# A change to a kernel

A Trainium2 kernel in raw Bass. Each change is traced through the code before it is run; then its result is given, and at the end why.

## The inputs

From the reference program:

~~~python
D_MODEL = 1024
BATCH = 1
SEQ = 256
DEPTH = 2
CHUNK = 64
N_MIXERS = 2
N_ATTN_LAYERS = (DEPTH + 1) // 2
N_REC_LAYERS = DEPTH // 2
N_HEADS = 16
HEAD_DIM = D_MODEL // N_HEADS
LEFT_CHUNKS = 8
BAND_CHUNKS = LEFT_CHUNKS + 1
BAND = BAND_CHUNKS * CHUNK
MAX_REL_DIST = 128
N_REL = 2 * MAX_REL_DIST + 1
NEG_INF = -1e30
D_RNN = D_MODEL
N_RG_BLOCKS = 8
RG_BLOCK = D_RNN // N_RG_BLOCKS
CONV_WIDTH = 4
RG_C = 8.0
D_FF = 4 * D_MODEL
RMS_EPS = 1e-6
DEPTH_2 = 1
HEAD_DIM_2 = 64
ATTN_WIDTH = D_MODEL // 2
N_ATTN_HEADS = ATTN_WIDTH // HEAD_DIM_2
N_KV_HEADS = 2
KV_WIDTH = N_KV_HEADS * HEAD_DIM_2
WINDOW = 128
BLOCK = 128
ROPE_THETA = 500000.0
ROTARY_DIM = HEAD_DIM_2 // 4
POOL_WINDOWS = (2, 4, 8, 16)
N_POOL_GROUPS = len(POOL_WINDOWS)
POOL_WIDTH = D_MODEL // 2
POOL_GROUP_WIDTH = POOL_WIDTH // N_POOL_GROUPS
MIX_WIDTH = ATTN_WIDTH + POOL_WIDTH
IN_WIDTH = ATTN_WIDTH + 2 * KV_WIDTH + POOL_WIDTH
D_FF_2 = 2816
EPS = 1e-6
_drawn_inputs = setup_inputs
def setup_inputs(seed=0):
    out = dict(first_inputs(seed))
    for name, value in second_inputs(seed + 1).items():
        if name != "x":
            out[name + "_2"] = value
    return out
def setup_inputs(seed=0):
    import zlib
    import numpy as np
    out = dict(_drawn_inputs(seed))
    spreads = {}
    factors = {'rec_b_ga': 28.226,
     'rec_b_gx': 8.0,
     'rec_b_o': 4.418,
     'sink_logits_2': 30.501,
     'ffn2_norm_2': 3.067}
    for name, (base, spread) in spreads.items():
        noise = np.random.default_rng([zlib.crc32(name.encode()), seed]).standard_normal(out[name].shape)
        drawn = base * np.exp(spread * noise) if base else spread * noise
        out[name] = jnp.asarray(drawn.astype(out[name].dtype))
    for name, factor in factors.items():
        out[name] = (out[name] * factor).astype(out[name].dtype)
    return out
~~~

## The kernel

This version passes the check below. Parts that the changes do not touch are left out, as marked.

~~~python
from dataclasses import dataclass, field
import numpy as np
import concourse.bass as bass
from concourse import mybir
F32 = mybir.dt.float32
F32R = mybir.dt.float32r
BF16 = mybir.dt.bfloat16
ACT = mybir.ActivationFunctionType
ALU = mybir.AluOpType
P = 128
S = 256
T = S // P
D = 1024
KB = D // P
# ... lines 15 to 28 left out
RING = 3
RAW = 6
LOOK = RING - 1
HALF = D // 2
VECTORS = [("norm_mix0", 8), ("norm_mlp0", 8), ("norm_mix1", 8), ("norm_mlp1", 8), ("norm_final", 8),
# ... lines 34 to 39 stand in the diff
    n0: int
    nu: int
    pairs: int
    g0: int
    @property
    def each(self):
        return self.nu + 1
# ... lines 47 to 52 stand in the diff
        return self.n0 + self.each * (p + 2) - 2 if p < self.pairs - 1 else self.n0 + self.each * self.pairs - 1
N_V, N_QK, N_WO = 0, 4, 12
FM0 = Ffn(M0, 16, 1, 16, 0)
N_REC, N_RO = 48, 56
FM1 = Ffn(M1, 60, 1, 16, 16)
FF1 = Ffn(F1, 92, 2, 11, 32)
N_MIX, N_OUT = 125, 130
FF2 = Ffn(F2, 134, 2, 11, 43)
TOTAL = 167
G_NU2 = 32
def bcast(ap, *dims):
    return bass.AP(tensor=ap.tensor, offset=ap.offset, ap=[list(ap.ap[0])] + [list(d) for d in dims])
def pair(ap):
    return ap.rearrange("p (b s) -> p b s", b=2)
def r32(ap):
    return ap.bitcast(F32)
def build(nc, A, out):
    def sb(name, shape, dt=F32):
        return nc.alloc_sbuf_tensor(name, shape, dt)[tuple(slice(None) for _ in shape)]
    raw = [sb(f"raw{i}", [P, PIECE]) for i in range(RAW)]
# ... lines 73 to 79 stand in the diff
    zeros = sb("zeros", [P, P], BF16)
# ... lines 81 to 86 stand in the diff
    cols = sb("cols", [P, ncols])
    extra = sb("extra", [P, 4 * KB])
    gate_w = sb("gate_w", [P, 2, KB, P])
    pool_w = sb("pool_w", [P, PG, P])
    tiny = sb("tiny", [P, 6, 4])
    sink = sb("sink", [P, HEADS_2])
    vbuf = sb("v", [P, T, D])
    work_bytes = 47 * 1024
    work = nc.alloc_sbuf_tensor("work", [P, work_bytes // 4], F32)
    bank = [nc.alloc_psum_tensor(f"bank{i}", [P, 512], F32)[:, :] for i in range(8)]
    acc = [[bank[0], bank[1]], [bank[2], bank[3]]]
    def at(kib, *shape):
        n, o = int(np.prod(shape)), int(kib * 256)
        assert (o + n) * 4 <= work_bytes, (kib, shape)
        v = work[:, o:o + n]
        if len(shape) == 1:
            return v
        names = "abcd"[:len(shape)]
        return v.rearrange(f"p ({' '.join(names)}) -> p {' '.join(names)}", **dict(zip(names, shape)))
# ... lines 106 to 112 left out
    sem = nc.alloc_semaphore
    landed = [sem(f"landed{i}") for i in range(RAW)]
    hi_done, lo_done, used = sem("hi_done"), sem("lo_done"), sem("used")
    x_in = [sem(f"x_in{t}") for t in range(T)]
    vec_in = [sem(f"vec_in{g}") for g in range(2)]
    in_rel, in_bias, in_gate_a, in_gate_x, in_pool_w, in_sink, in_b_o, in_norm_final, in_norm_last, \
        in_rope, in_mats, in_mask2, in_pool_m = (sem(f"in_{n}") for n in (
            "rel", "bias", "gate_a", "gate_x", "pool_w", "sink", "b_o", "norm_final", "norm_last", "rope", "mats",
            "mask2", "pool_m"))
    er_out, out_done = sem("er_out"), sem("out_done")
    consts = sem("consts")
    vec_turned, cols_done = sem("vec_turned"), sem("cols_done")
    acc_done, h_added, ss_done = sem("acc_done"), sem("h_added"), sem("ss_done")
    turned, xhi_done, xlo_done = sem("turned"), sem("xhi_done"), sem("xlo_done")
    ss_both, var_done, rstd_done, diag_done, spread_done, rms_done = (sem(n) for n in (
# ... lines 128 to 135 stand in the diff
    conv_pad, x_left, y_left, conv_first, conv_tap, gates_done, r_done, ig_done, nt_done, bx_done = (sem(n) for n in (
        "conv_pad", "x_left", "y_left", "conv_first", "conv_tap", "gates_done", "r_done", "ig_done", "nt_done",
        "bx_done"))
    a_done, sq_done, m_done, mult_done, b_dve, b_pool, hs_done, y_done, o_done, xT_read, h_bo = (sem(n) for n in (
        "a_done", "sq_done", "m_done", "mult_done", "b_dve", "b_pool", "hs_done", "y_done", "o_done", "xT_read",
        "h_bo"))
    mix_left, pc_closed, pc_left, pool_d, d_left, k_rot, v_turned, v2_done = (sem(n) for n in (
        "mix_left", "pc_closed", "pc_left", "pool_d", "d_left", "k_rot", "v_turned", "v2_done"))
    kc_done, k2_done, qcos_done, q_rot, qsin_done, q2_done, pool_y = (sem(n) for n in (
        "kc_done", "k2_done", "qcos_done", "q_rot", "qsin_done", "q2_done", "pool_y"))
    last_h, last_ss, last_sum, last_var, last_root, last_r, last_hn, last_left, last_right = (sem(n) for n in (
# ... lines 147 to 171 left out
    assert len(pieces) == TOTAL
    vec_rows = at(0, 2, P)
    VEC_ROWS = [P, ncols - P]
# ... lines 175 to 187 stand in the diff
    er_dram = nc.dram_tensor("er_scratch", [N_HEADS, ER], F32, kind="Internal").ap()
    BP = S + CONV - 1
    xb, xc, rr, nt = at(4, KB, BP), at(13, KB, S), at(21, KB, S), at(29, KB, S)
    ig, sq = [at(37 + i, S) for i in range(2)], [at(39 + i, S) for i in range(2)]
    bo = at(41, D)
    nf = at(8, D)
    q2, k2, v2 = at(24, 4, S), at(28, 4, S), vbuf[:, :, 0:P]
    cs_t, mats, mask2 = at(18, 2, S), at(20, 5, P), at(32, T, S)
    pcT, dT, pool_m = at(4, T, 4 * P), at(8, PG, S), at(36, T, PG, S)
    kv = at(12, 2 * S)
# ... lines 198 to 203 left out
    class Heads:
        def __init__(self, name, pairs, widths, q, k, v, masks, pt, pp, sinks):
# ... lines 206 to 210 left out
            self.qkhi, self.qklo, self.s, self.tm, self.nm, self.ex, self.tr, self.pt0, self.pt1, self.pv, self.rc, \
                self.oo = (sem(f"{name}_{k}") for k in ("qkhi", "qklo", "s", "tm", "nm", "ex", "tr", "pt0", "pt1",
                                                       "pv", "rc", "o"))
            if sinks:
                self.sd, self.es, self.sa = (sem(f"{name}_{k}") for k in ("sd", "es", "sa"))
# ... lines 216 to 220 left out
        def cut(self, t):
# ... lines 222 to 228 left out
    def rms_pair():
        return bcast(rms, [0, 2], [1, S])
# ... lines 231 to 234 left out
    def sync(e):
        for t in range(T):
            e.dma_start(h[:, t, :], A["x"][t * P:(t + 1) * P, :]).then_inc(x_in[t], 16)
        for n, src in enumerate(pieces):
            if n >= RAW:
                e.wait_ge(lo_done, n - RAW + 1)
            dst = raw[n % RAW].rearrange("p (k c) -> p k c", k=src.shape[1])
            e.dma_start(dst, src).then_inc(landed[n % RAW], 16)
        for t in range(T):
            for half, ready in enumerate((last_left, last_right)):
                here = slice(half * HALF, (half + 1) * HALF)
                e.wait_ge(ready, t + 1)
                e.dma_start(out[t * P:(t + 1) * P, here], res[:, t, here]).then_inc(out_done, 16)
# ... lines 248 to 250 left out
    def scalar(e):
        def hi(n):
            e.wait_ge(landed[n % RAW], 16 * (n // RAW + 1))
            if n >= RING:
                e.wait_ge(used, n - RING + 1)
            e.activation(w_hi[n % RING], raw[n % RAW], ACT.Copy).then_inc(hi_done, 1)
# ... lines 257 to 260 left out
        def square(j, half, t):
            if j:
                e.wait_ge(h_added, 4 * (j - 1) + 2 * half + t + 1)
            else:
                e.wait_ge(x_in[t], 16)
            i = 2 * half + t
            e.activation(junk[:, i, :], h[:, t, half * HALF:(half + 1) * HALF], ACT.Square,
                         accum_out=ssq[:, i:i + 1]).then_inc(ss_done, 1)
        def turn(j, later):
# ... lines 270 to 272 left out
                x_hi(j, k)
            hi(later)
            for t in range(T):
# ... lines 276 to 293 stand in the diff
                e.activation(at(4 * t, D), h[:, t, :], ACT.Square, accum_out=ssq2[:, t:t + 1]).then_inc(hn_ss, 1)
        def feed_forward(f):
            hi(f.n0 + LOOK)
            if f.nu == 2:
                hi(f.n0 + 1 + LOOK)
                if f.j == F1:
# ... lines 300 to 313 left out
        def split_qk(a, j):
            for x, xh in ((a.q, qk_home(j)[0][0]), (a.k, qk_home(j)[0][1])):
                if j >= 2:
                    e.wait_ge(a.s, 2 * j - 2)
                e.activation(xh, x[:, j, :], ACT.Copy).then_inc(a.qkhi, 1)
# ... lines 319 to 329 left out
        def copy_turned(a, j):
# ... lines 331 to 334 left out
            e.activation(a.pt[1][:, 0:n], bank[7][:, 0:n], ACT.Copy).then_inc(a.pt1, 1)
        def heads_to_xT(slot, dst, k):
            e.wait_ge(oT_turned, k + 1)
            e.activation(xT_hi[:, 2 * slot:2 * slot + 2, :], pair(dst), ACT.Copy).then_inc(mix_hi, 1)
# ... lines 339 to 346 left out
        for k in range(4, KB):
            x_hi(L0, k)
        hi(1)
        for half in range(2):
            for t in range(T):
                square(L0, half, t)
        e.wait_ge(sp_step, 2)
        e.activation(sp[2], sp[1], ACT.Exp).then_inc(sp_exp, 1)
        for n in (2, 3, 4):
# ... lines 356 to 362 stand in the diff
                e.activation(vbuf[:, t, half * 512:(half + 1) * 512], acc[t][half], ACT.Copy,
                             scale=rstd[:, t:t + 1]).then_inc(v_done, 1)
        hi(5)
# ... lines 366 to 394 left out
        def gates(n):
            dst = bank[n % 4]
# ... lines 397 to 438 left out
        def pc_leave(t):
            if t == 0:
                e.wait_ge(pc_closed, 1)
            else:
                e.wait_ge(used, N_MIX + 4)
            e.activation(pcT[:, t, :], pc_bank[t], ACT.Copy, scale=rstd[:, t:t + 1]).then_inc(pc_left, 1)
        def d_leave(p):
            e.wait_ge(pool_d, p + 1)
            e.activation(dT[:, 2 * p:2 * p + 2, :], pair(d_bank[p]), ACT.Copy).then_inc(d_left, 1)
        def pool_split(p, homes):
            e.wait_ge(pool_y, 2 * p + 2)
            if p:
                e.wait_ge(used, N_MIX + 5)
            for i in range(2):
                e.activation(homes[i], y_bank[p][:, i * S:(i + 1) * S], ACT.Copy,
# ... lines 454 to 457 left out
        for t in range(T):
            e.activation(v2[:, t, :], bank[7][:, t * P:(t + 1) * P], ACT.Copy).then_inc(v2_done, 1)
        hi(N_MIX + 4)
        e.wait_ge(q2_done, 1)
        split_qk(a2, 0)
# ... lines 463 to 469 stand in the diff
        exps(a2, 1)
        hi(N_OUT + 1)
        d_leave(0)
        d_leave(1)
        pool_split(0, [z_hi[:, 2, i * S:(i + 1) * S] for i in range(2)])
        pool_split(1, [xT_hi[:, 2 + i, :] for i in range(2)])
# ... lines 476 to 490 left out
        for t in range(T):
            for half in range(2):
                i = 2 * t + half
                e.wait_ge(last_h, i + 1)
# ... lines 495 to 497 left out
            e.activation(root[:, t:t + 1], var[:, t:t + 1], ACT.Sqrt).then_inc(last_root, 1)
            e.wait_ge(last_r, t + 1)
            e.wait_ge(last_hn, t + 1)
            e.activation(res[:, t, 0:HALF], hn[:, t, 0:HALF], ACT.Copy,
                         scale=rstd[:, t:t + 1]).then_inc(last_left, 1)
    def vector(e):
        def lo(n):
            e.wait_ge(hi_done, n + 1)
            e.tensor_tensor(w_lo[n % RING], raw[n % RAW], r32(w_hi[n % RING]), ALU.subtract).then_inc(lo_done, 1)
        def add(j, n_next, half, t):
            here = slice(half * HALF, (half + 1) * HALF)
            if (half, t) == (1, 1):
# ... lines 510 to 516 stand in the diff
            e.scalar_tensor_tensor(out=xT_lo[:, k, :], in0=turn_banks[j][k % 4][:, 0:S], scalar=gains[j][:, k:k + 1],
                                   in1=r32(xT_hi[:, k, :]), op0=ALU.mult, op1=ALU.subtract).then_inc(xlo_done, 1)
        def variance(j):
            e.wait_ge(ss_done, 4 * j + 4)
            e.tensor_tensor(var, ssq[:, 0:2], ssq[:, 2:4], ALU.add).then_inc(ss_both, 1)
            e.wait_ge(ss_both, j + 1)
            e.tensor_scalar(var, var, 1.0 / D, EPS, ALU.mult, ALU.add).then_inc(var_done, 1)
        def diags(j):
# ... lines 525 to 534 stand in the diff
                x_lo(j, k)
            for t in range(T):
                add(j, n_next, 1, t)
            for k in range(4, KB):
# ... lines 539 to 573 stand in the diff
            e.wait_ge(zhi_done, g_ + 1)
            e.wait_ge(z_f, g_ + 1)
            e.tensor_tensor(z_lo[:, s, :], z, r32(z_hi[:, s, :]), ALU.subtract).then_inc(zlo_done, 1)
# ... lines 577 to 583 stand in the diff
        def normed_variance():
            e.wait_ge(hn_ss, 2)
            e.tensor_scalar(var, ssq2, 1.0 / D, EPS, ALU.mult, ALU.add).then_inc(hn_var, 1)
        def both_rstds():
            e.wait_ge(hn_rstd, 1)
            e.wait_ge(hn_done, 2)
            e.tensor_tensor(rstd, rstd, rstd2, ALU.mult).then_inc(rstd_both, 1)
        def feed_forward(f):
            if f.j == F1:
                normed_h()
            lo(f.n0 + LOOK)
            if f.j == F1:
                normed_variance()
            if f.nu == 2:
                lo(f.n0 + 1 + LOOK)
# ... lines 599 to 606 stand in the diff
                n = f.ups(p)
                if n + LOOK < TOTAL:
                    lo(n + LOOK)
                if f.nu == 2:
# ... lines 611 to 614 left out
                if n + f.nu + LOOK < TOTAL:
                    lo(n + f.nu + LOOK)
# ... lines 617 to 621 left out
        def mask_and_max(a, j, hd):
# ... lines 623 to 625 left out
            for t in range(T):
                c = 2 * hd + t
                e.tensor_tensor_reduce(a.pp[hd][:, a.cut(t)], bank[4 + hd][:, a.cut(t)], a.masks(j, hd, t), 1.0, NEG,
                                       ALU.add, ALU.max, mx[:, c:c + 1]).then_inc(a.tm, 1)
# ... lines 630 to 664 left out
        def heads_to_xT(slot, dst, k):
            here = slice(2 * slot, 2 * slot + 2)
# ... lines 667 to 700 left out
        def qk_leave(m):
            to = (kT if m % 2 else qT)[:, m // 2 * 2:m // 2 * 2 + 2, :]
            e.wait_ge(used, N_QK + m + 1)
            e.scalar_tensor_tensor(out=to, in0=pair(bank[1 + m % 3]), scalar=1.0 if m % 2 else QSCALE,
                                   in1=rms_pair(), op0=ALU.mult, op1=ALU.mult).then_inc(qk_left, 1)
# ... lines 706 to 730 left out
        e.tensor_copy(er[0:N_HEADS, FAR:ER], bcast(table[0:N_HEADS, FAR:FAR + 1], [0, ER - FAR])).then_inc(er_far, 1)
        lo(5)
        spread(L0)
# ... lines 734 to 740 stand in the diff
        qk_leave(1)
        e.wait_ge(v_done, 4)
        e.wait_ge(bias_done, 1)
# ... lines 744 to 780 left out
        def conv(p):
            for n in (2 * p, 2 * p + 1):
                e.wait_ge(conv_first, n + 1)
                for tap in range(1, CONV):
                    if tap > 1:
                        e.wait_ge(conv_tap, 3 * n + tap - 1)
                    e.scalar_tensor_tensor(out=xc[:, n, :], in0=xb[:, n, tap:tap + S],
                                           scalar=col("conv_w", tap * KB + n), in1=xc[:, n, :], op0=ALU.mult,
                                           op1=ALU.add).then_inc(conv_tap, 1)
        def y_pair(p):
            e.wait_ge(used, N_REC + 4 + p + 1)
            e.tensor_tensor(xb[:, 2 * p:2 * p + 2, 0:S], pair(bank[[5, 6, 7, 4][p]]), rms_pair(),
                            ALU.mult).then_inc(y_left, 1)
        def scan(n):
# ... lines 795 to 801 left out
            e.tensor_tensor_scan(nt[:, n, :], rr[:, n, :], xc[:, n, :], 0.0, ALU.mult, ALU.add).then_inc(hs_done, 1)
        def mixed(p):
# ... lines 804 to 807 left out
            for n in (2 * p, 2 * p + 1):
                e.wait_ge(mix_hi, 4 + n + 1)
                e.tensor_tensor(xT_lo[:, n, :], xc[:, n, :], r32(xT_hi[:, n, :]),
                                ALU.subtract).then_inc(mix_lo, 1)
        e.wait_ge(ss_done, 4 * L1 + 4)
        e.tensor_scalar(xb[:, :, 0:CONV - 1], bcast(vec("b_in")[:, 0:1], [1, KB], [0, CONV - 1]), -1.0, None,
# ... lines 814 to 820 stand in the diff
            conv(p)
            x_pair(p + 1)
        lo(N_REC + 6)
# ... lines 824 to 826 left out
        for n in range(KB):
            e.wait_ge(sq_done, n + 1)
            e.scalar_tensor_tensor(out=nt[:, n, :], in0=sq[n % 2], scalar=1.0, in1=nt[:, n, :], op0=ALU.add,
# ... lines 830 to 851 left out
        def mix_leave(m, dst, scale=1.0):
# ... lines 853 to 855 left out
        def rope_q(i):
            e.wait_ge(mix_left, 2 + i)
            e.tensor_tensor(q2[:, 2 * i:2 * i + 2, :], pair(qf), two(cos), ALU.mult).then_inc(qcos_done, 1)
            e.wait_ge(q_rot, i + 1)
            e.wait_ge(k2_done, i + 1)
            e.tensor_tensor(pair(tq), pair(rot_bank[i]), two(sin), ALU.mult).then_inc(qsin_done, 1)
            e.wait_ge(qcos_done, i + 1)
            e.wait_ge(qsin_done, i + 1)
            e.tensor_tensor(q2[:, 2 * i:2 * i + 2, :], q2[:, 2 * i:2 * i + 2, :], pair(tq),
                            ALU.add).then_inc(q2_done, 1)
        def rope_k(g):
# ... lines 867 to 872 left out
            e.tensor_tensor(k2[:, 2 * g:2 * g + 2, :], two(tq[:, 0:S]), two(tq[:, S:2 * S]),
                            ALU.add).then_inc(k2_done, 1)
# ... lines 875 to 879 left out
                                       op1=ALU.subtract).then_inc(mix_lo, 1)
        def masks(j):
            for hd in range(2):
# ... lines 883 to 889 stand in the diff
        e.wait_ge(in_rope, 16)
        rope_k(0)
        mix_leave(1, pair(qf), QSCALE)
# ... lines 893 to 926 left out
        store_o(a2, 3)
        heads_to_xT(3, bank[4], 17)
        lo(FF2.n0)
# ... lines 930 to 935 stand in the diff
                    e.wait_ge(used, TOTAL)
# ... lines 937 to 944 stand in the diff
            e.wait_ge(last_ss, 2 * t + 2)
            if t:
                e.wait_ge(last_r, t)
            v = var[:, t:t + 1]
            e.tensor_tensor(v, ssq[:, 2 * t:2 * t + 1], ssq[:, 2 * t + 1:2 * t + 2], ALU.add).then_inc(last_sum, 1)
            e.wait_ge(last_sum, t + 1)
            e.tensor_scalar(v, v, 1.0 / D, EPS, ALU.mult, ALU.add).then_inc(last_var, 1)
            e.wait_ge(last_root, t + 1)
            e.reciprocal(rstd[:, t:t + 1], root[:, t:t + 1]).then_inc(last_r, 1)
            e.wait_ge(last_r, t + 1)
            e.wait_ge(last_hn, t + 1)
            e.tensor_scalar(res[:, t, HALF:], hn[:, t, HALF:], rstd[:, t:t + 1], None, ALU.mult).then_inc(last_right, 1)
    def gpsimd(e):
        def rstds(j):
            e.wait_ge(var_done, j + 1)
            e.tensor_tensor(rstd, var, minus_half, ALU.pow).then_inc(rstd_done, 1)
# ... lines 961 to 964 left out
        e.memset(ones, 1.0).then_inc(consts, 1)
# ... lines 966 to 977 left out
        e.memset(bias[0:CHUNK, :, 0:CHUNK], NEG).then_inc(bias_done, 1)
        e.dma_start(gate_w[:, 0], A["w_ga"].rearrange("n c e -> c n e")).then_inc(in_gate_a, 16)
# ... lines 980 to 986 stand in the diff
            e.wait_ge(x_left, p + 1)
            for n in (2 * p, 2 * p + 1):
                e.tensor_scalar(xc[:, n, :], xb[:, n, 0:S], col("conv_w", n), conv_bias[:, n:n + 1], ALU.mult,
                                ALU.add).then_inc(conv_first, 1)
# ... lines 991 to 1010 left out
        e.wait_ge(in_b_o, 16)
        e.wait_ge(turned, KB * L1 + KB)
# ... lines 1013 to 1019 stand in the diff
        e.tensor_tensor(rstd2, var, minus_half, ALU.pow).then_inc(hn_rstd, 1)
        e.dma_start(cs_t, A["rope"]).then_inc(in_rope, 16)
# ... lines 1022 to 1024 left out
        rstds(X2)
        rstds(F2)
        e.dma_start(nf, row_bcast(A["norm_last"], D)).then_inc(in_norm_last, 16)
    def tensor(e):
# ... lines 1029 to 1031 left out
        def u_block(n, k, dst):
            whi = w_hi[n % RING].rearrange("p (k c) -> p k c", k=KB)
            wlo = w_lo[n % RING].rearrange("p (k c) -> p k c", k=KB)
            for b in range(2):
                o, cut = dst[:, b * S:(b + 1) * S], slice(b * P, (b + 1) * P)
                e.matmul(o, whi[:, k, cut], xT_hi[:, k, :], start=(k == 0 and b == 0), stop=False,
                         skip_group_check=True)
                e.matmul(o, whi[:, k, cut], xT_lo[:, k, :], start=False, stop=False, skip_group_check=True)
# ... lines 1040 to 1049 stand in the diff
                    between[k]()
        def d_part(n, lhs, t, kks, halves, first=False, last=False):
            whi = w_hi[n % RING].rearrange("p (k c) -> p k c", k=2)
            wlo = w_lo[n % RING].rearrange("p (k c) -> p k c", k=2)
            for kk in kks:
                xhi, xlo = lhs(kk, t)
                for x, ws in ((xhi, (whi, wlo)), (xlo, (whi,))):
                    for w in ws:
                        for half in halves:
                            mm = e.matmul(acc[t][half], x, w[:, kk, half * 512:(half + 1) * 512],
# ... lines 1060 to 1062 left out
        def d_piece(n, lhs, first=False):
            split(n)
            d_part(n, lhs, 0, (0, 1), (0, 1), first)
            d_part(n, lhs, 1, (0, 1), (0, 1), first).then_inc(used, 1)
# ... lines 1067 to 1081 left out
        def closing(two, j, rest=None):
            n2, lhs2 = two
            split(n2)
            for t in range(T):
                d_part(n2, lhs2, t, (0, 1), (0,), last=True).then_inc(acc_done, 1)
# ... lines 1087 to 1090 left out
            d_part(n2, lhs2, 0, (0, 1), (1,), last=True).then_inc(acc_done, 1)
# ... lines 1092 to 1094 left out
            d_part(n2, lhs2, 1, (0, 1), (1,), last=True).then_inc(used, 1)
        def closing_tokens(one, two, closed):
            (n1, lhs1), (n2, lhs2) = one, two
# ... lines 1098 to 1138 stand in the diff
            one, two = ((f.down(x), from_z(x % f.bufs)) for x in (p - 1, p))
            z_ready(p - 1)
            split(one[0])
            if j_next is None:
                d_part(*one, 0, (0, 1), (0, 1))
                z_ready(p)
                split(two[0])
                d_part(*two, 0, (0, 1), (0, 1), last=True).then_inc(last_closed, 1)
                closing_tokens(one, two, last_closed)
            else:
# ... lines 1149 to 1151 left out
                closing(two, j_next, lambda: d_part(*one, 1, (0, 1), (1,)).then_inc(used, 1))
        def scores(a, j):
            (q_hi, k_hi), (q_lo, k_lo) = qk_home(j)
            e.wait_ge(a.qklo, 2 * j + 2)
            for hd in range(2):
# ... lines 1157 to 1159 left out
                for t in range(T):
                    dst, w, tok = bank[4 + hd][:, a.cut(t)], a.widths[t], slice(t * P, (t + 1) * P)
                    e.matmul(dst, q_hi[r, tok], k_hi[r, 0:w], start=True, stop=False)
                    e.matmul(dst, q_hi[r, tok], k_lo[r, 0:w], start=False, stop=False)
                    mm = e.matmul(dst, q_lo[r, tok], k_hi[r, 0:w], start=False, stop=True)
                mm.then_inc(a.s, 1)
# ... lines 1166 to 1175 left out
        def apply_weights(a, j):
# ... lines 1177 to 1180 left out
            for hd in range(2):
                for t in range(T):
                    mine = [(i, kt) for i, (tt, kt) in enumerate(a.tiles) if tt == t]
                    for m, (i, kt) in enumerate(mine):
                        cols_ = a.values(j, hd)[0]
                        o = (2 * hd + t) * P
                        mm = e.matmul(bank[6][:, o:o + cols_.stop - cols_.start], a.pt[hd][:, i * P:(i + 1) * P],
# ... lines 1188 to 1203 left out
        for i in range(2):
            e.wait_ge(xlo_done, KB * L0 + 2 * i + 2)
            d_piece(N_V + i, from_xT(i), first=(i == 0))
        one, two = (N_V + 2, from_xT(2)), (N_V + 3, from_xT(3))
        e.wait_ge(xlo_done, KB * L0 + KB)
# ... lines 1209 to 1211 left out
        d_part(*two, 0, (0, 1), (0, 1), last=True).then_inc(v_closed, 1)
        closing_tokens(one, two, v_closed)
        spread(L0)
        def qk_piece(m, steps=()):
            n, dst = N_QK + m, bank[1 + m % 3]
# ... lines 1217 to 1220 left out
            for k in range(KB):
                mm = u_block(n, k, dst)
                if k == KB - 1:
                    mm.then_inc(used, 1)
                if steps and k in (1, 3, 4, 6):
                    steps[(1, 3, 4, 6).index(k)]()
        def nothing():
            pass
# ... lines 1229 to 1235 stand in the diff
                         lambda: turn_weights(a1, m - 3, 1), lambda: apply_weights(a1, m - 3)))
        def out_beside(a, j, n, lhs, first=False):
            turn_weights(a, j - 1, 0)
# ... lines 1239 to 1242 left out
            d_part(n, lhs, 1, (0, 1), (0, 1), first).then_inc(used, 1)
# ... lines 1244 to 1255 left out
        d_part(N_WO, from_xT(0), 1, (0, 1), (0, 1), True).then_inc(used, 1)
# ... lines 1257 to 1276 left out
        closing(two, M0, lambda: d_part(*one, 1, (0, 1), (1,)).then_inc(used, 1))
        feed_forward(FM0, L1)
        def gates(n):
            dst = bank[n % 4]
# ... lines 1281 to 1284 left out
            e.matmul(dst[:, S:2 * S], gate_w[:, 1, n, :], xc[:, n, :], start=True, stop=True).then_inc(gates_done, 1)
# ... lines 1286 to 1289 left out
        for m in range(2, 6):
            n, dst = N_REC + m, bank[[6, 4, 5, 6][m - 2]]
# ... lines 1292 to 1294 left out
            for k in range(KB):
                mm = u_block(n, k, dst)
                if k == KB - 1:
                    mm.then_inc(used, 1)
                if k == 3:
# ... lines 1300 to 1306 stand in the diff
        for k in range(KB):
            u_block(N_REC + 7, k, bank[4]).then_inc(xT_read if k < KB - 1 else used, 1)
        for i in range(2):
# ... lines 1310 to 1314 left out
        for t, half in ((0, 0), (1, 0), (0, 1)):
            d_part(*one, t, (0, 1), (half,))
        e.wait_ge(mix_lo, 4 + 8)
        closing(two, M1, lambda: d_part(*one, 1, (0, 1), (1,)).then_inc(used, 1))
        feed_forward(FM1, F1)
        feed_forward(FF1, X2)
        def pc_part(i, t, kks):
            n = N_MIX + 2 + i
            whi = w_hi[n % RING].rearrange("p (k c) -> p k c", k=4)
            wlo = w_lo[n % RING].rearrange("p (k c) -> p k c", k=4)
            tok = slice(t * P, (t + 1) * P)
            for kk in kks:
                k = 4 * i + kk
                e.matmul(pc_bank[t], xT_hi[:, k, tok], whi[:, kk, :], start=(k == 0), stop=False, skip_group_check=True)
                e.matmul(pc_bank[t], xT_hi[:, k, tok], wlo[:, kk, :], start=False, stop=False, skip_group_check=True)
                mm = e.matmul(pc_bank[t], xT_lo[:, k, tok], whi[:, kk, :], start=False, stop=(k == KB - 1),
                              skip_group_check=True)
            return mm
        def turn_kv():
            e.wait_ge(mix_left, 1)
            e.wait_ge(in_mats, 16)
            for g in range(KV_2):
# ... lines 1337 to 1343 stand in the diff
        def rot_q(i):
            e.wait_ge(mix_left, 2 + i)
            if i:
                e.wait_ge(a2.tm, 8)
            e.matmul(rot_bank[i], mats[:, 0, :], qf, start=True, stop=True).then_inc(q_rot, 1)
        def pool_means(p):
            e.wait_ge(in_pool_m, 16)
            e.wait_ge(pc_left, 2)
            for i in range(2):
# ... lines 1353 to 1355 left out
                mm = e.matmul(d_bank[p][:, i * S + BAND0:(i + 1) * S], pcT[:, 1, g * P:(g + 1) * P],
                              pool_m[:, 1, g, BAND0:], start=False, stop=True, skip_group_check=True)
            mm.then_inc(pool_d, 1)
# ... lines 1359 to 1370 left out
        pc_part(0, 1, range(4)).then_inc(used, 1)
# ... lines 1372 to 1501 left out
~~~

## The check

Each version is built for the chip and then run in the instruction-level simulator with its race detector on. The run must end, and the outputs must be finite and agree with the reference within bounds. A version can fail by a data race, a semaphore race, a deadlock, NaN or inf, wrong values, a read of memory that it has not written, or a refusal by the build. The simulator fills memory that was never written with NaN and refuses most reads of bytes that still belong to an earlier tile.

## Change 1, to the kernel above

~~~diff
--- before.py
+++ after.py
@@ -34,6 +34,8 @@
            ("ffn1_norm", 8), ("mix_norm", 8), ("ffn2_norm", 8), ("b_in", 16), ("conv_b", 8), ("b_ga", 8),
            ("b_gx", 8), ("a_param", 8), ("conv_w", 8 * CONV), ("pool_scale", PG)]
 L0, M0, L1, M1, F1, X2, F2 = range(7)
+SPREAD = {j: i + 1 for i, j in enumerate((L0, L1, F1, X2, F2))}
+SCALED = {L1: 1, F1: 2, X2: 3}
 @dataclass
 class Ffn:
     j: int
@@ -47,6 +49,11 @@
     @property
     def bufs(self):
         return 3 if self.nu == 1 else 2
+    def sums(self, p, i):
+        return (self.g0 if self.nu == 1 else 2 * self.g0 - G_NU2) + self.nu * p + i + 1
+    def banks(self, p, i):
+        b = 4 + 2 * (p % 2 if self.nu == 1 else i)
+        return b, b + 1
     def ups(self, p):
         return self.n0 if p == 0 else self.n0 + self.each * p - 1
     def down(self, p):
@@ -73,7 +80,8 @@
     w_hi = [sb(f"w_hi{i}", [P, PIECE], F32R) for i in range(RING)]
     w_lo = [sb(f"w_lo{i}", [P, PIECE], F32R) for i in range(RING)]
     h = sb("h", [P, T, D])
-    xT_hi, xT_lo = sb("xT_hi", [P, KB, S], F32R), sb("xT_lo", [P, KB, S], F32R)
+    xT = sb("xT", [P, KB, 2, S], F32R)
+    xT_hi, xT_lo = xT[:, :, 0, :], xT[:, :, 1, :]
     z_hi, z_lo = sb("z_hi", [P, 3, 2 * S], F32R), sb("z_lo", [P, 3, 2 * S], F32R)
     rms = sb("rms", [P, S])
     ident, ones = sb("ident", [P, P]), sb("ones", [P, S])
@@ -81,6 +89,7 @@
     diag = sb("diag", [P, T, P])
     rstd, rstd2, var = sb("rstd", [P, T]), sb("rstd2", [P, T]), sb("var", [P, T])
     root = sb("root", [P, T])
+    down_scale = sb("down_scale", [P, T])
     minus_half = sb("minus_half", [P, T])
     ssq, ssq2 = sb("ssq", [P, 2 * T]), sb("ssq2", [P, T])
     ncols = sum(n for _, n in VECTORS)
@@ -128,8 +137,9 @@
         "ss_both", "var_done", "rstd_done", "diag_done", "spread_done", "rms_done"))
     hn_done, hn_ss, hn_var, hn_rstd, rstd_both = (sem(n) for n in ("hn_done", "hn_ss", "hn_var", "hn_rstd", "rstd_both"))
     v_closed, last_closed = sem("v_closed"), sem("last_closed")
-    z_t, z_f, zhi_done, zlo_done = sem("z_t"), sem("z_f"), sem("zhi_done"), sem("zlo_done")
-    z_g, z_s = sem("z_g"), sem("z_s")
+    z_f, zhi_done, zlo_done = sem("z_f"), sem("zhi_done"), sem("zlo_done")
+    z_g, z_s, z_low, z_sum = sem("z_g"), sem("z_s"), sem("z_low"), sem("z_sum")
+    scale_done = sem("scale_done")
     sp_step, sp_exp, er_near, er_far, bias_done, v_done, qk_left = (sem(n) for n in (
         "sp_step", "sp_exp", "er_near", "er_far", "bias_done", "v_done", "qk_left"))
     oT_turned, mix_hi, mix_lo = sem("oT_turned"), sem("mix_hi"), sem("mix_lo")
@@ -175,13 +185,13 @@
     junk = at(0, 2 * T, HALF)
     turn_banks = [[bank[i] for i in {L0: (5, 6, 7, 4), X2: (6, 7, 4, 5)}.get(j, (6, 7, 0, 2))] for j in range(7)]
     MIX_BANK = {0: 0, 1: 2, 4: 0}
+    spread_bank = {L0: bank[7], L1: bank[7], F1: bank[1], X2: bank[7], F2: bank[1]}
     a_ = vec("a_param")
     spp, spn, gg = extra[:, 0:KB], extra[:, KB:2 * KB], extra[:, 2 * KB:3 * KB]
     conv_bias = extra[:, 3 * KB:]
     gains = [vec("norm_mix0"), vec("norm_mlp0"), vec("norm_mix1"), vec("norm_mlp1"), gg, vec("mix_norm"),
              vec("ffn2_norm")]
-    acc_scale = [None, 1.0, 1.0, 1.0, 1.0, 0.5, 1.0]
-    tmp = [at(0, 2 * S), at(2, 2 * S), at(4, 2 * S)]
+    tmp, low = [at(0, 2 * S), at(2, 2 * S), at(4, 2 * S)], at(6, 2 * S)
     table, er = at(4, FAR + 1), at(5.5, ER)
     sp = [at(7 + i / 16, KB) for i in range(6)]
     qT, kT, bias = at(24, KB, S), at(32, KB, S), at(8, N_HEADS, S)
@@ -276,18 +286,23 @@
                 square(j, 1, t)
             for k in range(4, KB):
                 x_hi(j, k)
+        def low_leaves(f, p, i):
+            e.wait_ge(used, f.ups(p) + i + 1)
+            if f.sums(p, i) > 1:
+                e.wait_ge(z_sum, 2 * f.sums(p, i) - 2)
+            for b, n in enumerate(f.banks(p, i)):
+                e.activation(low[:, b * S:(b + 1) * S], bank[n][:, S:2 * S], ACT.Copy).then_inc(z_low, 1)
         def gate(f, p):
+            low_leaves(f, p, 0)
             e.wait_ge(z_g, f.g0 + p - G_NU2 + 1)
             e.activation(tmp[0], tmp[0], ACT.Silu).then_inc(z_s, 1)
         def z_finish(f, p):
             g, s = f.g0 + p, p % f.bufs
-            e.wait_ge(z_t if f.nu == 1 else z_f, g + 1)
+            low_leaves(f, p, f.nu - 1)
+            e.wait_ge(z_f, g + 1)
             if p >= f.bufs:
                 e.wait_ge(used, f.down(p - f.bufs) + 1)
-            if f.nu == 1:
-                e.activation(z_hi[:, s, :], tmp[0], ACT.Square).then_inc(zhi_done, 1)
-            else:
-                e.activation(z_hi[:, s, :], tmp[2], ACT.Copy).then_inc(zhi_done, 1)
+            e.activation(z_hi[:, s, :], tmp[f.nu], ACT.Copy).then_inc(zhi_done, 1)
         def normed_squares():
             for t in range(T):
                 e.wait_ge(hn_done, t + 1)
@@ -356,7 +371,7 @@
             hi(n)
         for t in range(T):
             e.wait_ge(v_closed, t + 1)
-            e.wait_ge(rstd_done, L0 + 1)
+            e.wait_ge(rstd_done, SPREAD[L0])
             for half in range(2):
                 if t and half:
                     e.wait_ge(used, N_V + 4)
@@ -463,7 +478,7 @@
         split_qk(a2, 1)
         hi(N_OUT)
         exps(a2, 0)
-        e.wait_ge(rstd_done, X2 + 1)
+        e.wait_ge(rstd_done, SPREAD[X2])
         pc_leave(0)
         pc_leave(1)
         copy_turned(a2, 0)
@@ -510,7 +525,8 @@
                 e.wait_ge(used, n_next)
             else:
                 e.wait_ge(acc_done, 3 * (j - 1) + 2 * half + t + 1)
-            e.scalar_tensor_tensor(out=h[:, t, here], in0=acc[t][half], scalar=acc_scale[j], in1=h[:, t, here],
+            by = down_scale[:, t:t + 1] if j in SCALED else 1.0
+            e.scalar_tensor_tensor(out=h[:, t, here], in0=acc[t][half], scalar=by, in1=h[:, t, here],
                                    op0=ALU.mult, op1=ALU.add).then_inc(h_added, 1)
         def x_lo(j, k):
             e.wait_ge(xhi_done, KB * j + k + 1)
@@ -525,10 +541,12 @@
             if j == F1:
                 e.wait_ge(rstd_both, 1)
             else:
-                e.wait_ge(rstd_done, j + 1)
+                e.wait_ge(rstd_done, SPREAD[j])
             for t in range(T):
                 e.tensor_scalar(diag[:, t, :], ident, rstd[:, t:t + 1], None, ALU.mult).then_inc(diag_done, 1)
         def turn(j, n_next):
+            if j in SCALED:
+                e.wait_ge(scale_done, SCALED[j])
             for t in range(T):
                 add(j, n_next, 0, t)
             for k in range(4):
@@ -539,35 +557,35 @@
                 x_lo(j, k)
             variance(j)
             lo(n_next + 1)
-            if j != F1:
+            if j in SPREAD and j != F1:
                 diags(j)
         def spread(j):
-            e.wait_ge(spread_done, j + 1)
-            e.tensor_copy(rms, bank[7][:, 0:S]).then_inc(rms_done, 1)
+            e.wait_ge(spread_done, SPREAD[j])
+            e.tensor_copy(rms, spread_bank[j][:, 0:S]).then_inc(rms_done, 1)
+        def sums(f, p, i, t):
+            e.wait_ge(used, f.ups(p) + i + 1)
+            for b, n in enumerate(f.banks(p, i)):
+                e.wait_ge(z_low, 2 * f.sums(p, i) - 1 + b)
+                here = slice(b * S, (b + 1) * S)
+                e.tensor_tensor(t[:, here], bank[n][:, 0:S], low[:, here], ALU.add).then_inc(z_sum, 1)
+            e.wait_ge(z_sum, 2 * f.sums(p, i))
         def gate(f, p):
-            e.wait_ge(used, f.ups(p) + 1)
+            sums(f, p, 0, tmp[0])
             if p == 0:
-                e.wait_ge(rms_done, f.j + 1)
-            e.tensor_tensor(pair(tmp[0]), pair(bank[4 + p % f.bufs * 2]), rms_pair(), ALU.mult).then_inc(z_g, 1)
+                e.wait_ge(rms_done, SPREAD[f.j])
+            e.tensor_tensor(pair(tmp[0]), pair(tmp[0]), rms_pair(), ALU.mult).then_inc(z_g, 1)
         def z_finish(f, p):
             g_, s = f.g0 + p, p % f.bufs
-            src = bank[4 + s * f.nu + f.nu - 1]
-            e.wait_ge(used, f.ups(p) + f.nu)
             if f.nu == 1:
                 t, z = tmp[0], tmp[1]
-                if p == 0:
-                    e.wait_ge(rms_done, f.j + 1)
-                else:
+                sums(f, p, 0, t)
+                if p:
                     e.wait_ge(zhi_done, g_)
-                e.scalar_tensor_tensor(out=pair(t), in0=pair(src), scalar=0.0, in1=rms_pair(), op0=ALU.max,
-                                       op1=ALU.mult).then_inc(z_t, 1)
-                e.wait_ge(z_t, g_ + 1)
-                e.tensor_tensor(z, t, t, ALU.mult).then_inc(z_f, 1)
+                e.scalar_tensor_tensor(out=z, in0=t, scalar=0.0, in1=t, op0=ALU.max, op1=ALU.mult).then_inc(z_f, 1)
             else:
                 g, u, z = tmp
-                e.tensor_tensor(pair(u), pair(src), rms_pair(), ALU.mult).then_inc(z_t, 1)
+                sums(f, p, 1, u)
                 e.wait_ge(z_s, g_ - G_NU2 + 1)
-                e.wait_ge(z_t, g_ + 1)
                 if p:
                     e.wait_ge(zhi_done, g_)
                 e.tensor_tensor(z, g, u, ALU.mult).then_inc(z_f, 1)
@@ -577,7 +595,7 @@
         def normed_h():
             e.wait_ge(in_norm_final, 16)
             e.wait_ge(turned, KB * F1 + KB)
-            e.wait_ge(rstd_done, F1 + 1)
+            e.wait_ge(rstd_done, SPREAD[F1])
             for t in range(T):
                 e.scalar_tensor_tensor(out=h[:, t, :], in0=h[:, t, :], scalar=rstd[:, t:t + 1], in1=nf, op0=ALU.mult,
                                        op1=ALU.mult).then_inc(hn_done, 1)
@@ -599,8 +617,12 @@
             if f.j == F1:
                 both_rstds()
                 diags(F1)
-            spread(f.j)
-            if f.nu == 2:
+            if f.nu == 1:
+                e.wait_ge(var_done, f.j + 1)
+                e.reciprocal(down_scale, var).then_inc(scale_done, 1)
+            else:
+                spread(f.j)
+                e.tensor_scalar(down_scale, rstd, 0.5, None, ALU.mult).then_inc(scale_done, 1)
                 gate(f, 0)
             z_finish(f, 0)
             for p in range(1, f.pairs):
@@ -734,7 +756,7 @@
         lo(6)
         e.wait_ge(sp_exp, 1)
         small_steps(4)
-        e.wait_ge(rms_done, L0 + 1)
+        e.wait_ge(rms_done, SPREAD[L0])
         qk_leave(0)
         lo(7)
         small_steps(4)
@@ -814,7 +836,7 @@
                         ALU.mult).then_inc(conv_pad, 1)
         lo(N_REC + 2)
         spread(L1)
-        e.wait_ge(rms_done, L1 + 1)
+        e.wait_ge(rms_done, SPREAD[L1])
         x_pair(0)
         for p in range(3):
             lo(N_REC + p + 3)
@@ -883,7 +905,7 @@
                 mask_and_max(a2, j, hd)
         lo(N_MIX + 2)
         spread(X2)
-        e.wait_ge(rms_done, X2 + 1)
+        e.wait_ge(rms_done, SPREAD[X2])
         e.wait_ge(ss_done, 4 * X2 + 4)
         mix_leave(0, pair(kv))
         lo(N_MIX + 3)
@@ -930,6 +952,7 @@
         turn(F2, FF2.n0)
         feed_forward(FF2)
         e.wait_ge(in_norm_last, 16)
+        e.wait_ge(scale_done, 4)
         for t in range(T):
             for half in range(2):
                 if (t, half) == (1, 1):
@@ -937,8 +960,8 @@
                 else:
                     e.wait_ge(last_closed, 2 * t + half if t else 1)
                 here = slice(half * HALF, (half + 1) * HALF)
-                e.scalar_tensor_tensor(out=h[:, t, here], in0=acc[t][half], scalar=0.5, in1=h[:, t, here],
-                                       op0=ALU.mult, op1=ALU.add).then_inc(last_h, 1)
+                e.scalar_tensor_tensor(out=h[:, t, here], in0=acc[t][half], scalar=down_scale[:, t:t + 1],
+                                       in1=h[:, t, here], op0=ALU.mult, op1=ALU.add).then_inc(last_h, 1)
                 e.wait_ge(last_h, 2 * t + half + 1)
                 hn_ = e.tensor_tensor(hn[:, t, here], h[:, t, here], nf[:, here], ALU.mult)
             hn_.then_inc(last_hn, 1)
@@ -980,7 +1003,6 @@
         e.dma_start(gate_w[:, 1], A["w_gx"].rearrange("n c e -> c n e")).then_inc(in_gate_x, 16)
         e.dma_start(pool_w, A["pool_w"].rearrange("n c e -> c n e")).then_inc(in_pool_w, 16)
         e.dma_start(sink, row_bcast(A["sink"], HEADS_2)).then_inc(in_sink, 16)
-        rstds(M0)
         rstds(L1)
         e.dma_start(bo, row_bcast(A["b_o"], D)).then_inc(in_b_o, 16)
         def conv(p):
@@ -1013,7 +1035,6 @@
         e.wait_ge(ss_done, 4 * L1 + 4)
         for t in range(T):
             e.tensor_tensor(h[:, t, :], h[:, t, :], bo, ALU.add).then_inc(h_bo, 1)
-        rstds(M1)
         e.dma_start(nf, row_bcast(A["norm_final"], D)).then_inc(in_norm_final, 16)
         rstds(F1)
         e.wait_ge(hn_var, 1)
@@ -1040,10 +1061,20 @@
                 last = e.matmul(o, wlo[:, k, cut], xT_hi[:, k, :], start=False, stop=(k == KB - 1),
                                 skip_group_check=True)
             return last
-        def u_piece(n, dst, between=None):
+        def u_wide(n, k, banks):
+            whi = w_hi[n % RING].rearrange("p (k c) -> p k c", k=KB)
+            wlo = w_lo[n % RING].rearrange("p (k c) -> p k c", k=KB)
+            for b, i in enumerate(banks):
+                cut = slice(b * P, (b + 1) * P)
+                e.matmul(bank[i], whi[:, k, cut], xT[:, k, :, :].rearrange("p b s -> p (b s)"), start=(k == 0),
+                         stop=False, skip_group_check=True)
+                last = e.matmul(bank[i][:, 0:S], wlo[:, k, cut], xT_hi[:, k, :], start=False, stop=(k == KB - 1),
+                                skip_group_check=True)
+            return last
+        def u_piece(n, dst, between=None, block=u_block):
             split(n)
             for k in range(KB):
-                mm = u_block(n, k, dst)
+                mm = block(n, k, dst)
                 if k == KB - 1:
                     mm.then_inc(used, 1)
                 if between and k in between:
@@ -1098,41 +1129,39 @@
             d_part(n1, lhs1, 1, (0, 1), (0, 1)).then_inc(used, 1)
             d_part(n2, lhs2, 1, (0, 1), (0,), last=True).then_inc(closed, 1)
             d_part(n2, lhs2, 1, (0, 1), (1,), last=True).then_inc(used, 1)
-        def first_u_piece(j, n, dst):
+        def first_u_piece(j, n, dst, block=u_block):
             split(n)
             for k in range(KB):
                 e.wait_ge(xlo_done, KB * j + k + 1)
-                mm = u_block(n, k, dst)
+                mm = block(n, k, dst)
                 if k == 1:
                     for i in range(4, KB):
                         turn(j, i)
             mm.then_inc(used, 1)
         def spread(j):
             for t in range(T):
-                e.wait_ge(diag_done, 2 * j + t + 1)
-                sp_ = e.matmul(bank[7][:, t * P:(t + 1) * P], ones[:, 0:P], diag[:, t, :], start=True, stop=True)
+                e.wait_ge(diag_done, 2 * SPREAD[j] - 1 + t)
+                sp_ = e.matmul(spread_bank[j][:, t * P:(t + 1) * P], ones[:, 0:P], diag[:, t, :], start=True, stop=True)
             sp_.then_inc(spread_done, 1)
         def feed_forward(f, j_next):
-            def ups(p, between=None):
+            def ups(p):
                 for i in range(f.nu):
-                    if p >= f.bufs:
-                        e.wait_ge(z_g if f.nu == 2 and i == 0 else z_t,
-                                  f.g0 + p - f.bufs + 1 - (G_NU2 if f.nu == 2 and i == 0 else 0))
-                    if p == 1 and i == 1:
-                        e.wait_ge(rms_done, f.j + 1)
-                    u_piece(f.ups(p) + i, bank[4 + p % f.bufs * f.nu + i], between if i == 0 else None)
+                    before = p - 2 if f.nu == 1 else p - 1
+                    if before >= 0:
+                        e.wait_ge(z_sum, 2 * f.sums(before, i))
+                    u_piece(f.ups(p) + i, f.banks(p, i), None, u_wide)
             def z_ready(p):
                 e.wait_ge(zhi_done, f.g0 + p + 1)
                 e.wait_ge(zlo_done, f.g0 + p + 1)
-            first_u_piece(f.j, f.n0, bank[4])
+            first_u_piece(f.j, f.n0, f.banks(0, 0), u_wide)
             for i in range(1, f.nu):
-                u_piece(f.n0 + i, bank[4 + i])
+                u_piece(f.n0 + i, f.banks(0, i), {7: lambda: spread(f.j)}, u_wide)
             for p in range(1, f.pairs - 1):
-                ups(p, {3: lambda: spread(f.j)} if p == 1 else None)
+                ups(p)
+                z_ready(p - 1)
                 if p == 1:
                     for i in range(4):
                         e.matmul(bank[i][:, 0:2], zeros, zeros[:, 0:2], start=True, stop=False, skip_group_check=True)
-                z_ready(p - 1)
                 d_piece(f.down(p - 1), from_z((p - 1) % f.bufs))
             p = f.pairs - 1
             ups(p)
@@ -1229,7 +1258,7 @@
         qk_piece(0)
         qk_piece(1)
         qk_piece(2, (nothing, lambda: scores(a1, 0), nothing, nothing))
-        e.wait_ge(rms_done, L0 + 1)
+        e.wait_ge(rms_done, SPREAD[L0])
         e.wait_ge(bias_done, 1)
         for m in range(3, 8):
             qk_piece(m, (lambda: turn_weights(a1, m - 3, 0), lambda: scores(a1, m - 2),
@@ -1300,7 +1329,7 @@
                     gates(2 * m - 4)
                 if k == 6:
                     gates(2 * m - 3)
-        e.wait_ge(rms_done, L1 + 1)
+        e.wait_ge(rms_done, SPREAD[L1])
         u_piece(N_REC + 6, bank[7])
         e.wait_ge(x_left, 4)
         split(N_REC + 7)
@@ -1337,7 +1366,7 @@
                 e.matmul(k_bank[g][:, 0:S], mats[:, 1 + 2 * g, :], kv[:, 0:S], start=True, stop=True)
                 e.matmul(k_bank[g][:, S:2 * S], mats[:, 2 + 2 * g, :], kv[:, 0:S], start=True,
                          stop=True).then_inc(k_rot, 1)
-            e.wait_ge(rms_done, X2 + 1)
+            e.wait_ge(rms_done, SPREAD[X2])
             for t in range(T):
                 e.transpose(bank[7][:, t * P:(t + 1) * P], kv[:, S + t * P:S + (t + 1) * P], ident).then_inc(
                     v_turned, 1)
~~~

### Trace

1. The hunks, in order.
- `SPREAD` renumbers the rstd/diag/spread/rms waits; `SCALED` numbers the `scale_done` waits. `sums` and `banks` are new methods.
- `xT` is one tensor and `xT_hi`, `xT_lo` are views of it. `down_scale` is new.
- `z_t` goes. `z_low`, `z_sum`, `scale_done` come. `spread_bank` is bank 1 for F1 and F2.
- `low = at(6, 2*S)` is new.
- ACT gains `low_leaves`; `z_finish` copies `tmp[f.nu]`.
- DVE: `add` scales by `down_scale`; `sums` reads PSUM; the squared relu is unscaled; `scale_done` is posted.
- Pool: `rstds(M0)` and `rstds(M1)` are removed.
- PE: `u_wide` fills two banks per piece; spread and zeroing matmuls move.

2. Does the sum numbering join up? FM0 gives 1..16, FM1 17..32, FF1 (2·32−32)+1 = 33 up to 54, FF2 (86−32)+1 = 55 onward. It is continuous, with two increments each of `z_low` and `z_sum` per sum.

3. Do ACT and DVE meet in one PSUM bank? ACT copies `bank[n][:, S:2*S]` for b=0, then b=1. DVE waits `z_low >= 2*sums-1+b` before bank b. At sum 1, DVE reads bank 4 after `z_low` 1 while ACT reads bank 5, and takes bank 5 after `z_low` 2. Before refilling, PE waits `z_sum >= 2*f.sums(before, i)`: for nu=1, p=2 reuses banks 4/5 after sum p=0; for nu=2, p=1 waits for p=0. The last pairs follow the same rule. ACT overwrites `low` only after `z_sum >= 2*sums-2`. This closes.

4. Is `u_wide` arithmetically and legally sound? `xT[:, k]` is 512 adjacent fp32 columns and the output is exactly one 2 KiB bank. The first matmul starts both halves, and `wlo*hi` adds to the first half. The sum is hi·hi + lo·hi + hi·lo, as before. It has one start per bank, on its own bank, so no other group's bits are cleared.

5. Is the scaling right? In FM, relu(u·r)² becomes relu(u)²·r², and `reciprocal(down_scale, var)` is r², since `var` already holds mean+EPS. It is applied through `SCALED[L1]` = 1 and `SCALED[F1]` = 2. FF1 leaves u unscaled and uses 0.5·rstd for X2 (count 3); FF2 posts count 4, and the tail waits for 4. FM0's `reciprocal` runs before the next `variance` on the same engine, after `var_done`. The values agree.

6. Do the renumbered rstd counts fit? With M0 and M1 dropped, the increments are L0 1, L1 2, F1 3, X2 4, F2 5, as in `SPREAD`. `diag_done` is two each, so `2*SPREAD[j]-1+t` fits. `var_done` still rises once per norm, so `rstds` may keep j+1.

7. Is bank 1 free for the F1/F2 spread? DVE's adds from bank 1 precede x_lo for k≥4, which the first up piece awaits. The spread follows the second piece. The zeroing matmul of banks 0..3 now comes after `z_ready(0)`, and DVE's `spread(f.j)` copy precedes that z. Ordered. The spread also needs no later piece than DVE has already split, so no cycle appears there.

8. Does `low` collide? It spans 6 to 8 KiB, inside `junk` (0..8) and the F1 `normed_squares` scratch. Those are written by ACT itself, which then writes `low`. The Trainium skill says ScalarE's queue is strict FIFO. The next layer's squares wait `h_added`, which DVE posts after its sums. Nothing here reads the scratch values. No failure is established.

9. What did the removed Pool calls guard? `rstds` begins with `e.wait_ge(var_done, j + 1)`. `rstds(M0)` was followed at once by `rstds(L1)`, which waits a later count, so the `bo` DMA behind it keeps its guard.
`rstds(M1)` was followed by `e.dma_start(nf, row_bcast(A["norm_final"], D))`. `nf = at(8, D)` is 4 KiB at 8..12 KiB. `xb = at(4, KB, BP)`, with BP = 259, is 8·259·4 = 8288 bytes from 4 KiB, ending near 12.09 KiB. Row n starts at 4096 + 1036·n: row 3 is bytes 7204..8240, row 4 is 8240..9276, row 7 ends at 12384. The DMA into 8192..12288 thus overwrites rows 4..6, the end of row 3 and nearly all of row 7.

10. Is `xb` dead when that DMA starts? `y_pair(p)` writes `xb[:, 2*p:2*p+2, 0:S]` after `used >= N_REC+4+p+1`; for p=3 that means the last recurrence up-projection. These y values must then be activated and multiplied by the scan result before `mixed(p)` makes `xT_lo`. That is late in the L1 mixer.
The new Pool order is `wait_ge(in_b_o, 16)`, `wait_ge(turned, KB*L1+KB)`, `wait_ge(ss_done, 4*L1+4)`, two `h` adds, then the DMA. All three waits are met around the start of the L1 mixer. None concerns y.

11. Could another order save it? Before the change, `var_done >= M1+1` came after the M1 turn, whose adds follow the closing of N_RO, whose operands need every `mix_lo`; the y reads were therefore finished. The next Pool call, `rstds(F1)`, stands after the DMA and cannot delay it. Earlier Pool work includes `conv(p)`, which waits `x_left`, and orders the x use of `xb`. Left-out lines 991 to 1010 may hold gate and b steps, and the multiply by y is also left out (804 to 807). The printed DVE `mixed` subtracts from `xc`, and no printed Pool line awaits its inputs. Work done by Pool on scan inputs would still precede the scan and the y product.

12. What follows? The DMA runs on its own engines; `in_norm_final` is awaited only by F1's `normed_h`. Nothing printed orders its write to 8..12 KiB against y's write or read in rows 3..7. The race detector would see DMA against DVE or ACT accesses in those bytes. Were it undetected, y would be replaced by norm weights and the values would be wrong.

13. Weighing: the wide matmul, counts, banks and scaling close. The lost `var_done` wait ahead of the `nf` load is the one fault found, and it comes in the first half of the program. The remaining doubt is a hidden Pool wait that covers the last y read. The forecast is a data race on `xb` against `nf`.

Verdict before the run: it fails with a data race (chance of passing: 15 in 100).

### Result

The version failed with a data race.

~~~text
RaceCondition: Single-core race (core 0)
WRITE(work) without proper synchronization with prior op WRITE(work) which is DVE instruction #373, but this WRITE is only synchronized with DVE instructions through #372. The current op is SDMA packets on SWDGE queue 0 (qPoolDynamic) engines 0,1,2,3,4,5,6,7,8,9,10,11,12,13,14,15 (#8 on engine 0).
Prior Instruction I-2674 : DVE TensorTensor wait:S[used]>=54 out=[dt.float32@work_set+1542:[[12032, 128], [259, 2], [1, 256]]] in=[dt.float32@bank6_set:[[512, 128], [1, 512]], dt.float32@rms_set:[[256, 128], [0, 2], [1, 256]]] op=AluOpType.mult  update:S[y_left]++1
Current Instruction I-4036 :  PL DMACopy out=[dt.float32@work_set+2048:[[12032, 128], [1, 1024]]] in=[dt.float32@in_norm_final_set:[[0, 128], [1, 1024]]] queue=qPoolDynamic mode=Copy oob_is_err=True cce_op=AluOpType.bypass single_packet=False ant_dge_precooked=False  update:S[in_norm_final]+=16
~~~

## Trying a fix

Steps 9 to 12 found it. I-2674 is `y_pair(1)`: `used` >= 54, `bank6`, rows 2 and 3 of `xb` from word 1542. I-4036 is the `nf` load at word 2048. Its lost `var_done` wait must return, without the unused power.

~~~diff
--- before.py
+++ after.py
@@ -1036,4 +1036,5 @@
         for t in range(T):
             e.tensor_tensor(h[:, t, :], h[:, t, :], bo, ALU.add).then_inc(h_bo, 1)
+        e.wait_ge(var_done, M1 + 1)
         e.dma_start(nf, row_bcast(A["norm_final"], D)).then_inc(in_norm_final, 16)
         rstds(F1)
~~~

`var_done` reaches 4 only after the M1 turn, hence after `y_pair` and the y product. The wait leaves `rstd_done` at its new count, and the later increment follows on DVE, so the semaphore stays ordered. `normed_h` needs the load only in F1, so no cycle appears. The remaining risk is a second fault in FM1, FF1 or the tail that the race hid; the traced counts and banks make that unlikely. Chance of passing: 85 in 100.

The patched version failed with a data race.

~~~text
RaceCondition: Single-core race (core 0)
WRITE(work) without proper synchronization with prior op WRITE(work) which is Activation instruction #378, but this WRITE is only synchronized with Activation instructions through #374.
Prior Instruction I-1254 : ACT Activation wait:S[hn_done]>=2 out=[dt.float32@work_set+1024:[[12032, 128], [1, 1024]], dt.float32@ssq2_set+1:[[2, 128], [1, 1]]] in=[dt.float32@h_set+1024:[[2048, 128], [1, 1024]], 0, 1, 0] func=ActivationFunctionType.Square  update:S[hn_ss]++1
Current Instruction I-1257 : ACT Activation wait:S[z_sum]>=64 out=[dt.float32@work_set+1536:[[12032, 128], [1, 256]]] in=[dt.float32@bank4_set+256:[[512, 128], [1, 256]], 0, 1, 0] func=ActivationFunctionType.Copy  update:S[z_low]++1
~~~

### A second try, on top of the first

The first fault is gone: the FF1 squares wait `hn_done`, which follows the `nf` load, and a second fault that the race hid now shows. I-1254 is the second square of `normed_squares`, into words 1024 to 2047. I-1257 is the first copy of `low_leaves` in FF1, into word 1536, which is `low = at(6, 2*S)`; 64 is 2·33−2. Step 8 let this pass on queue order. The check wants completion, and neither `z_sum` nor the first up piece follows the squares; only DVE waited `hn_ss`. The change set it off by adding `low` there. ACT must wait `hn_ss` 2 itself. Other layers' squares precede `x_hi` for k = 7, whose chain reaches `used`, so only F1 needs it. A move of `low` would need space that the printed lines do not show free.

~~~diff
--- before.py
+++ after.py
@@ -308,4 +308,5 @@
                 e.wait_ge(hn_done, t + 1)
                 e.activation(at(4 * t, D), h[:, t, :], ACT.Square, accum_out=ssq2[:, t:t + 1]).then_inc(hn_ss, 1)
+            e.wait_ge(hn_ss, 2)
         def feed_forward(f):
             hi(f.n0 + LOOK)
~~~

Both squares post `hn_ss`, so the wait orders every later ACT write of `low` after them. It waits only on ACT work already issued, and the count ends at 2, so it adds no cycle and no semaphore race. Later copies are ordered through `z_sum`. FF2 follows squares that the `x_hi` chain covers. What remains is an unseen fault in FF1's two-piece loop or the tail, which the runs so far had not reached. Chance of passing: 80 in 100.

The patched version passed the check.

The run confirms both waits together under the check; it was not run on a chip. `e.wait_ge(hn_ss, 2)` supplies the missing order. "Other layers' squares precede `x_hi` for k = 7" is false for L0: its printed `x_hi` loop comes first, though no feed-forward follows there directly. The first try's "y product" rests partly on left-out lines.

## Why change 1 failed

The deciding rule is the check's: overlapping writes need ordering. The Trainium skill's overview calls unsynchronised concurrent access a real hazard. Before the change, the wait inside `rstds(M1)` protected the bytes that `xb` and `nf` share.

The second fault falls under the same rule within one engine, here ACT: the check does not take ACT's issue order for completion, so an ACT write that reuses the bytes of an earlier ACT write needs a wait, directly or through a chain, or an explicit drain, for that write to be complete. Whether the two ACT writes would cross on a chip was not run. Before the change no `low` lay in the F1 scratch, and DVE, which wrote `tmp` there, waited `hn_ss` in `normed_variance`.

On a chip, y would be overwritten before use, or a later y write would spoil `nf`; only a DMA later than every y use is harmless (not run).

The trace in hindsight. The forecast was right about the first failure, which step 9 decided. Steps 10 and 11 rested partly on left-out Pool and y-multiply lines, and the result settled that doubt: no hidden Pool wait covers the y write. Step 8 found the overlap of `low` with the F1 scratch but cleared it on queue order. The second run refuted that, and the patched version passed with both waits.

To carry over. When a computation is deleted from a queue, list the waits inside it and check which later instruction on that queue, such as a DMA into reused scratch bytes, depended on them for its ordering. When a new buffer is laid over old scratch, check that its first writes are held, by a wait, a chain of waits or an explicit drain, until the old scratch's writes, and the reads of it, are complete, even where one engine makes both writes.
